# A change to a kernel

A Trainium2 kernel in Tile. Each change is traced through the code before it is run; then its result is given, and at the end why.

## The reference

~~~python
import numpy as np
def setup_inputs():
    m, k, n = 4096, 4096, 4096
    return {
        "a": np.random.randn(m, k).astype(np.float32),
        "b": np.random.randn(k, n).astype(np.float32),
    }
def reference(a: np.ndarray, b: np.ndarray) -> np.ndarray:
    x = np.matmul(a, b)
    return 0.5 * x * (1 + np.tanh(np.sqrt(2 / np.pi) * (x + 0.044715 * x**3)))
import ml_dtypes as _ml_dtypes
import numpy as _np
_setup_inputs, _reference = setup_inputs, reference
def setup_inputs():
    def given(v):
        return v.astype(_np.float32) if getattr(v, "dtype", None) == _np.float64 else v
    return {name: given(v) for name, v in _setup_inputs().items()}
def reference(**inputs):
    out = _reference(**inputs)
    one = not isinstance(out, (tuple, list))
    got = [_np.asarray(v).astype(t) for v, t in zip([out] if one else out, ['float32'])]
    return got[0] if one else tuple(got)
import numpy as _np_drawn
_drawn = setup_inputs
def setup_inputs():
    _np_drawn.random.seed(234168313)
    return _drawn()
~~~

## The kernel

This version passes the check below. Parts that the changes do not touch are left out, as marked.

~~~python
from contextlib import ExitStack
import concourse.bass as bass
import concourse.tile as tile
from concourse import mybir
from concourse._compat import with_exitstack
F32 = mybir.dt.float32
F16 = mybir.dt.float16
BF16 = mybir.dt.bfloat16
U32 = mybir.dt.uint32
I32 = mybir.dt.int32
ACT = mybir.ActivationFunctionType
ALU = mybir.AluOpType
# ... lines 13 to 22 left out
QPH = 4
# ... lines 24 to 36 left out
QUARTER_A = {"1": "11", "2": "12", "4": "22"}
QUARTER_B = {"1": "11", "2": "21", "3": "22"}
MADE = ("5", "6", "7", "4")
RAW = {"P1": "11", "P2": "21", "P3": "22"}
NAMES = ("P1", "P2", "P3", "P4", "P5", "P6", "P7")
BUSY = {"PE": 20.2, "DVE": 15.3, "ACT": 20.4, "POOL": 12.2, "SP": 5.0}
UNDER_WAY = {"POOL": [(0.68, 12.2)] * 4}
# ... lines 44 to 57 stand in the diff
    "full": 0.861, "double": 1.722, "half": 0.876, "wide": 0.983,
    "sum": 1.19, "sums": 2.28, "sum/2": 0.66, "turn": 1.26, "add": 0.68, "add16": 0.69, "small": 0.35, "stat": 2.2,
    "copy": 0.59, "gelu": 0.63, "zero": 0.33, "wide_copy": 2.0, "part": 0.42, "square": 1.06, "weigh": 0.76, "weigh0": 0.5,
    "POOL": 0.56, "SP": 0.4,
}
EVERY = {
    "sum": 1.14, "sums": 2.2, "sum/2": 0.62, "add": 0.605, "add16": 0.62, "copy": 0.49, "gelu": 0.54, "square": 0.955, "weigh": 0.75, "weigh0": 0.4,
    "part": 0.34, "turn": 1.2,
}
# ... lines 67 to 76 stand in the diff
    6: modes_of(m="P1 P2 P3 P4 P5 P6 P7"),
    7: modes_of(m="P1 P2 P3 P4 P5 P6 P7"),
    8: modes_of(m="P1 P2 P3 P4 P5 P6 P7"),
    9: modes_of(m="P1 P2 P3 P4 P5 P6 P7"),
    10: modes_of(m="P1 P2 P3 P4 P5 P6 P7"),
    11: modes_of(m="P1 P2 P3 P4 P5 P6 P7"),
    12: modes_of(m="P1 P2 P3 P4 P5 P6 P7"),
    13: modes_of(m="P1 P2 P3 P4 P5 P6 P7"),
    14: modes_of(m="P1 P2 P3 P4 P5 P6 P7"),
    15: modes_of(m="P1 P2 P3 P4 P5 P6 P7"),
}
# ... lines 88 to 103 stand in the diff
CAST_SLACK = 60.0
CAST_BACK = 9
SLACK2 = 22.0
FIRST_SLACK = 300.0
# ... lines 108 to 120 stand in the diff
LATE_B = {"1": "11", "2": "21", "3": "22", "4": "21", "5": "12", "6": "11", "7": "12"}
CHANGED_A = (1, 2, 3)
CHANGED_B = {(nb, name) for nb, pairs in ((0, (4, 10, 14)), (2, (6, 8, 12))) for name in NAMES
             if all(name in GROUPS[g] for g in pairs)}
BANKS = ((1, 0), (0, 2), (1, 1), (0, 3), (0, 0), (0, 1), (1, 2), (1, 3))
SPARES = {0: [14], 1: (6, 7), 2: (6, 7), 3: (6, 7)}
ENERGY = {0: (8, 9), 1: (4, 5), 2: (4, 5), 3: (4, 5)}
EARLY = ()
# ... lines 129 to 142 stand in the diff
        for tok in r:
            st = self.state.setdefault(tok, [[], [], None, ()])
            deps.update(st[0])
            st[1].append(o)
        for tok in w:
            st = self.state.setdefault(tok, [[], [], None, ()])
            if batch is not None and st[2] == batch and not [x for x in st[1] if x is not o]:
                deps.update(st[3])
                st[0].append(o)
                continue
            st[3] = set(st[0]) | {x for x in st[1] if x is not o}
            deps.update(st[3])
            st[0], st[1], st[2] = [o], [], batch
        deps.discard(o)
        o.deps, o.succ, o.key = deps, [], self.now + (slack if eng != "PE" else 0.0)
        for d in deps:
            d.succ.append(o)
        o.need = self.now + (max(slack, SLACK2) if eng != "PE" else 0.0)
        o.key, o.need = (x - EARLIER.get(o.n, 0.0) - lead for x in (o.key, o.need))
        o.left, o.ready = len(deps), 0.0
        self.ops.append(o)
        if eng == "PE":
            self.now += dur
        return o
    def halves(self, toks):
        toks = [self.alias.get(t[:2], t) for t in toks]
# ... lines 169 to 183 left out
    def next_move(self, until):
        while True:
            heads = self.head(self.moved)
            later = [rows[0][2] for rows in self.moving.values() if rows and rows[0][2] > self.moved + 1e-9]
            total = sum(x[3] for x in heads.values())
            step, done = min(later, default=1e30) - self.moved, None
            for q, x in heads.items():
                need = x[1] * total / x[3]
                if need <= step:
                    step, done = need, q
            if self.moved + step > until:
                step, done = until - self.moved, None
# ... lines 196 to 200 left out
            if done is not None:
                return self.moving[done].pop(0)[0], done
            if self.moved >= until:
                return None
    def schedule(self):
        self.keys()
        pe = [o for o in self.ops if o.eng == "PE"]
        engines = sorted({o.eng for o in self.ops} - {"PE"})
        free = {e: BUSY.get(e, 0.0) for e in engines + ["PE"]}
        ready = {e: [] for e in engines}
        self.moving = {q: [[None, x, t, 1.0] for x, t in rows] for q, rows in UNDER_WAY.items()}
# ... lines 212 to 217 stand in the diff
        def finish(o):
            for s in o.succ:
                s.left -= 1
                late = 0.0 if s.eng == o.eng and not o.size else LAG
                if o.size and s.eng in ("DVE", "ACT"):
# ... lines 223 to 228 stand in the diff
            if n_pe < len(pe) and not pe[n_pe].left:
                at = max(free["PE"], pe[n_pe].ready)
                best = "PE"
            for e in engines:
                if ready[e] and out.get(e, 0) < LANES:
                    t = max(free[e], min(o.ready for o in ready[e]))
# ... lines 235 to 237 left out
            if ended is not None:
                o, q = ended
                out[q] -= 1
                if o is not None:
                    o.end = self.moved + 0.4
# ... lines 243 to 245 left out
                continue
# ... lines 247 to 250 left out
            else:
                def rank(x):
                    return not x.size and x.front > n_pe + FRONT, x.key, x.n
                o = min((x for x in ready[best] if x.ready <= at), key=rank)
                if not o.size:
                    near = [
                        x for x in ready[best] if at < x.ready < at + o.dur
                        and (x.key < min(o.key, at + o.dur) or x.front <= n_pe + NEAR < o.front)
                    ]
                    if near:
                        o = min(near, key=rank)
                        at = max(at, o.ready)
                ready[best].remove(o)
            o.start = at
            free[best] = at + o.every
            n_done += 1
            if o.size:
                self.moving.setdefault(best, []).append([o, o.size, at + o.dur + BEGIN, o.weight])
                out[best] = out.get(best, 0) + 1
                continue
            o.end = at + o.dur
            finish(o)
        while (ended := self.next_move(1e29)) is not None:
# ... lines 274 to 281 stand in the diff
    _, N = b.shape
    NCHK = K // KC
    a_v = a.rearrange("(x mm) (c g r) -> c g mm x r", mm=Q, g=4, r=RUN)
    b_v = b.rearrange("(c p j) n -> c p j n", p=P, j=NJ)
    with ExitStack() as ctx:
        pool = ctx.enter_context(tc.tile_pool(name="gen", bufs=2))
        psum_pool = ctx.enter_context(tc.tile_pool(name="gps", bufs=2, space=bass.MemoryType.PSUM))
        with tc.For_i(0, N, NC) as n0:
# ... lines 290 to 292 left out
            for t in range(M // P):
                at = pool.tile([P, NCHK, NJ, P], BF16, name="gA", tag="gA")
                for c in range(NCHK):
# ... lines 296 to 300 left out
                    nc.vector.transpose(
                        at[:, c, :, :].rearrange("p j (mb q) -> p j mb q", q=Q),
                        s.rearrange("p mb (q j) -> p j mb q", j=NJ),
# ... lines 304 to 321 left out
):
# ... lines 323 to 352 left out
    def cell(x):
        if x < 16:
            t = b_phys[x // 4, x // 2 % 2].rearrange("p x y -> p (x y)")
        elif x < 24:
            t = sums[(x - 16) // 2]
        else:
            t = stages[(x - 24) // 2].rearrange("p x r -> p (x r)")
        return t[:, (x % 2) * CELL : (x % 2 + 1) * CELL]
# ... lines 361 to 395 left out
        dst = dst.bitcast(U32).rearrange("p jj (mb q) -> p jj mb q", q=Q)
# ... lines 397 to 400 left out
    def raw_b(nb, quad, slot, c, h=None):
        return raw_b_to(chunk(slot * 4 + 2 * c).rearrange("p (j n) -> p j n", n=NC), nb, quad, c, h)
    def raw_b_to(t, nb, quad, c, h=None):
# ... lines 404 to 417 left out
    def weigh_row(dst, src, to=None):
        nc.scalar.activation(src if to is None else to, src, ACT.Square, accum_out=dst)
    def weigh_first(quad, c, xs, to=None):
# ... lines 421 to 498 left out
    groups = []
    for mb, order in enumerate(ROWS):
        groups += [(mb, nb) for nb in order]
    LAST = len(groups) - 1
    def place(gi, i, ih, jh):
        mb, nb = groups[gi]
        r0 = ih * MH + mb * TM + i * P
        c0 = jh * NH + nb * NC
        return r0, c0
    before = {}
    for n, whats in ((0, "A11_0a B12_0a A11_0b B12_0b T11_0a T11_0r T11_0s W11_0"),):
        for what in whats.split():
            half = what[-1] == "0" and what != "A11_0"
            if what[0] == "W":
                before.setdefault(n, []).append((weigh_first, (what[1:3], int(what[4]), range(NX))))
                continue
# ... lines 515 to 521 left out
    def first_steps():
        warm()
        table = pool.tile([P, 1], F32, name="table", tag="table")
        nc.vector.memset(table[:, :], 0.0)
        nc.scalar.activation(table[:, :], table[:, :], ACT.Gelu_apprx_tanh)
        for n in range(N_DIRECT):
            for fn, args in before.get(n, ()):
# ... lines 529 to 534 stand in the diff
        return plan.add("PE", COST[cost], fn, r=r, w=[("p", s, i)])
    def dve(cost, fn, r, w, **kw):
        return plan.add("DVE", COST[cost], fn, r=r, w=w, every=EVERY.get(cost), **kw)
    def act(cost, fn, r, w, **kw):
        return plan.add("ACT", COST[cost], fn, r=r, w=w, every=EVERY.get(cost), **kw)
    def dma(queue, dst, src, r, w, what, **kw):
        eng = {"POOL": nc.gpsimd, "SP": nc.sync}[queue]
        if what == "unit":
            what = "fetch" if queue == "POOL" else "store"
        weight = WEIGHT.get(what, 1.0)
        return plan.add(queue, COST[queue], lambda: eng.dma_start(out=dst, in_=src), r=r, w=w, size=MOVE[what] * SPREAD,
                        weight=weight, **kw)
    def c(x):
        return ("c", x)
    taken = [0]
    def choice(n):
        taken[0] += 1
        return min(CHOICE.get(taken[0], 0), n - 1)
    def new_cell():
        return free_cells.pop(choice(len(free_cells)))
    def new_unit():
        got = []
        for _ in range(2):
            pairs = [k for k, x in enumerate(free_cells) if x ^ 1 in free_cells[:k]]
            x = free_cells[pairs[choice(len(pairs))]] & ~1
            free_cells.remove(x)
            free_cells.remove(x + 1)
            got += [x, x + 1]
        return got
# ... lines 564 to 590 left out
        elif f in lent:
# ... lines 592 to 596 left out
    UNIT, PIECE = {}, {}
    def unit(nb, name):
        if (nb, name) not in UNIT:
# ... lines 600 to 602 left out
    def piece(nb, name, p):
        if (nb, name, p) not in PIECE:
# ... lines 605 to 607 left out
    def store_unit(nb, name, q, x, after=(), slack=18.0):
        dma("SP", unit(nb, name)[:, q, :], cell(x), [c(x)], [("u", nb, name, q)], "unit", after=after, slack=slack)
# ... lines 610 to 631 left out
    def a_quarter(src, q):
        if src[0] == "raw":
            t = a_phys[src[1], q // 2].rearrange("p x y -> p (x y)")
            return t[:, (q % 2) * CELL : (q % 2 + 1) * CELL], [("a", src[1], q // 2, h) for h in (0, 1)]
        x = src[1][q]
        return cell(x), [c(x)]
# ... lines 638 to 644 left out
    def combine2(dst, wtok, x, y, op, cost="sum", after=(), slack=18.0):
        (xa, xt), (ya, yt) = x, y
        def fn():
            nc.vector.tensor_tensor(out=dst, in0=xa, in1=ya, op=ALU.add if op > 0 else ALU.subtract)
        return dve(cost, fn, [*xt, *yt], wtok, after=after, slack=slack)
    def copy_quarter(x, src, q):
        ap, toks = a_quarter(src, q)
        act("wide_copy", lambda: nc.scalar.copy(out=cell(x), in_=ap), toks, [c(x)])
    def block(cells, op, x, y, qs=range(QPH)):
        for q in qs:
            combine2(cell(cells[q]), [c(cells[q])], a_quarter(x, q), a_quarter(y, q), op)
# ... lines 656 to 662 left out
    def quarter_pe(s, i, a_op, b_cell, start):
        ap, at = a_op
        def fn():
            products(bank(s, i), ap, cell(b_cell), start, True, i)
        pe(s, i, fn, [*at, c(b_cell)])
    def quarters(s, a_of, b_of, fresh, done=None, used=None):
        def quarter(q):
            a_op, x = a_of(q), b_of(q)
            for i in range(RT):
                quarter_pe(s, i, a_op, x, fresh and q == 0)
                if q == QPH - 1 and done:
                    done(i)
            if used:
                used(q, x)
        return [lambda q=q: quarter(q) for q in range(QPH)]
    def unsplit(*args):
        run(quarters(*args))
    def run(*lists):
        for row in zip(*lists):
            for fn in row:
                fn()
# ... lines 684 to 688 left out
        z.first = z.last = True
# ... lines 690 to 696 left out
    def part_pe(z, p):
# ... lines 698 to 705 left out
        for r in range(2):
            i = 2 * h + r
            def fn(i=i, r=r):
# ... lines 709 to 720 left out
    def copy_part(dst, src, cost="part"):
# ... lines 722 to 785 left out
    def stages_of(z, done=None, ready=None):
        z.ready = ready
# ... lines 788 to 803 left out
    def made_here(unit_cells, release=lambda p: None, ends=lambda: None):
        def quarter(kw):
# ... lines 806 to 817 left out
        at = {"1": "11", "2": "21", "3": "22", "4": "21", "5": "11", "6": "11", "7": "12"}
# ... lines 819 to 827 left out
    def made_beside(unit_cells):
        got = {}
        def quarter(kw):
# ... lines 831 to 835 left out
        def put(p, x, y, old=None):
# ... lines 837 to 858 left out
    def fetch_whole(nb, name):
        cells = new_unit()
        first = (nb, name) in FROM_INPUT and (nb, name) not in UNIT
# ... lines 862 to 873 left out
    def made_split(nb, name):
        cells = fetch_whole(nb, name)
# ... lines 876 to 878 left out
    def made_stored(nb, name):
        cells = fetch_whole(nb, name)
        got = {}
        def quarter(kw):
# ... lines 883 to 915 left out
    def out_of(gi, i, ih, jh, f, later=None):
        t = sm(f)
        act("gelu", lambda: nc.scalar.activation(t, t, ACT.Gelu_apprx_tanh), [("f", f)], [("f", f)])
        if later is None:
            store_out(gi, i, ih, jh, f)
        else:
            later.append(lambda after: store_out(gi, i, ih, jh, f, after))
    def store_out(gi, i, ih, jh, f, after=()):
# ... lines 924 to 927 left out
    def out_from(gi, i, ih, jh, s):
        f = new_small()
        act("gelu", lambda: nc.scalar.activation(sm(f), bank(s, i), ACT.Gelu_apprx_tanh),
            [], [("f", f), ("p", s, i)])
        store_out(gi, i, ih, jh, f)
    def copy_out(s, i, f=None):
        f = new_small() if f is None else f
        act("copy", lambda: nc.scalar.copy(out=sm(f), in_=bank(s, i)), [], [("f", f), ("p", s, i)])
        return f
    def add_bank(f, s, i, g=None):
        g = f if g is None else g
        dve("add", lambda: nc.vector.tensor_tensor(out=sm(g), in0=bank(s, i), in1=sm(f), op=ALU.add),
            [("f", f)], [("f", g), ("p", s, i)])
        return g
    def into_bank(f, s, i):
        dve("add", lambda: nc.vector.tensor_tensor(out=bank(s, i), in0=bank(s, i), in1=sm(f), op=ALU.add),
            [("f", f)], [("p", s, i)])
# ... lines 945 to 947 left out
    def turn_quad(mb, quad, slot, pairs, own=False, after=()):
        ih, kh = int(quad[0]) - 1, int(quad[1]) - 1
        n = NX // 2
        t = rows[ih]
        for h in range(2):
            k = pairs[next_stage[0] % len(pairs)]
            next_stage[0] += 1
            s = chunk(k).rearrange("p (x r) -> p x r", r=CH * RUN)
            toks = [c(k), c(k + 1)]
            x0 = (ih * MH + mb * TM) // Q + h * n
            batch = (mb, quad, h)
            for g in range(4):
                dma("POOL", s[g * Q : (g + 1) * Q, :, :], a_v[kh, g, :, x0 : x0 + n, :], [], toks,
                    "raw_a", batch=batch, slack=TURN_SLACK if own else TURN3, after=after)
            for cc in range(CH):
                src = s.rearrange("p x (c r) -> p c x r", c=CH)[:, cc]
                x = slice(h * n, (h + 1) * n)
                dst, out_toks = a_rows(slot, cc, h)
                dve("turn", lambda dst=dst, x=x, src=src: transpose(dst, x, src), toks, out_toks,
                    slack=TURN_SLACK if own else TURN3)
            f = None if own else WEIGH_TO
            inplace = f is None
            for x in range(n):
                r = h * n + x
                act("weigh", lambda x=x, r=r, s=s, f=f: nc.scalar.activation(
                    s[:, x, :] if f is None else small[f].bitcast(F16)[:, : 2 * RUN], s[:, x, :], ACT.Square,
                    accum_out=t[:, kh, r : r + 1]),
                    [] if inplace else toks, [("rows", ih), *(toks if inplace else [("f", f)])],
                    batch=("w", mb, quad, h), slack=SLACK)
        if (mb, ih) in seen_rows:
            dve("small", lambda: nc.vector.tensor_reduce(
                out=stats["a"][:, (2 * mb + ih) * NX : (2 * mb + ih + 1) * NX],
                in_=t.rearrange("p k x -> p x k"), axis=AX.X, op=ALU.add,
            ), [("rows", ih)], [("sa", mb, ih)], slack=60.0)
        seen_rows.add((mb, ih))
    def load_raw(nb, quad, slot):
        got = []
        for cc in range(CH):
# ... lines 986 to 989 left out
    energy, kept_changed = {}, set()
    def cast_unit(nb, name, after=()):
        for cc in range(CH):
# ... lines 993 to 1000 left out
    def square(slot, nb, quad, xs=range(8), by_dve=False, lead=0.0):
        half = quad[1]
        for x in xs:
            cx = slot * 4 + x // 2
            src = cell(cx)[:, (x % 2) * W : (x % 2 + 1) * W]
            first = (nb, half) not in energy
            if first:
                f = energy[nb, half] = ENERGY[nb][int(half) - 1]
            else:
                f = spare(nb)
            t = small[f].bitcast(BF16)[:, :W]
            if by_dve:
                dve("sum/2", lambda t=t, src=src: nc.vector.tensor_tensor(out=t, in0=src, in1=src, op=ALU.mult),
                    [c(cx)], [("f", f)], slack=60.0, lead=lead)
            else:
                act("square", lambda t=t, src=src: nc.scalar.activation(t, src, ACT.Square), [c(cx)], [("f", f)],
                    slack=60.0, lead=lead)
            if not first:
                e = energy[nb, half]
                u = small[e].bitcast(BF16)[:, :W]
                dve("add16", lambda t=t, u=u: nc.vector.tensor_tensor(out=u, in0=u, in1=t, op=ALU.add),
                    [("f", f)], [("f", e)], slack=60.0, lead=lead)
    energy["n"] = 0
    checks = iter(range(2 * NNB))
    def weigh_b(nb):
        for half in "12":
            k, e = next(checks), energy[nb, half]
            f = spare(nb)
            def fn(k=k, e=e, f=f):
                t, u = small[e].bitcast(BF16)[:, :W], small[f].bitcast(BF16)[:, :W]
                pair_ = t.rearrange("p (e m) -> p e m", e=2)
                nc.vector.tensor_tensor(out=u[:, :NC], in0=pair_[:, 0, :], in1=pair_[:, 1, :], op=ALU.add)
                nc.vector.transpose(u[:, NC:], u[:, :NC])
                nc.vector.tensor_reduce(
                    out=stats["b"][:, k * NX : (k + 1) * NX],
                    in_=u[:, NC:].rearrange("p (x q) -> p x q", q=Q), axis=AX.X, op=ALU.add,
                )
            dve("stat", fn, [("f", e), ("w0",)], [("f", f), ("sb", k)], slack=60.0)
    SB, SA, ST = (18, 19, 20, 21), (22, 23, 16, 17), (12, 13, 14, 15)
    slots = {"a": dict(a_slot), "b": dict(b_slot1)}
    def raw(quad):
        return ("raw", slots["a"][quad])
    def blk(cells):
        return ("blk", cells)
    def slot_cells(slot):
        return tuple(slot * 4 + q for q in range(QPH))
# ... lines 1047 to 1072 left out
        got = {}
# ... lines 1074 to 1085 left out
    def fetch_of(nb, name, make):
        if (nb, name) in FROM_INPUT and (nb, name) not in UNIT:
            cells = fetch_whole(nb, name)
        elif not make:
            return (lambda q: fetch_unit(nb, name, q)), (lambda q, x: free_cells.append(x))
        else:
            cells = [fetch_unit(nb, name, q) for q in range(QPH)]
# ... lines 1093 to 1095 left out
    def c11_direct(gi, X, Y):
        def seed(i):
            act("copy", lambda: nc.scalar.copy(out=bank(Y, i), in_=bank(X, i)), [], [("p", X, i), ("p", Y, i)])
        return seed
    def raw_group(gi, keep_units, makes, fetch=(), next_nb=None, turn=None, pending=None, ends=None):
        cut = RAW_CUT.get(gi, "").split()
        mb, nb = groups[gi]
        X, Y = 0, 1
        sl = dict(slots["b"])
        s11, s12, s21, s22 = (slot_cells(sl[x]) for x in ("11", "12", "21", "22"))
        def keep_(name, cells, qs=range(QPH)):
            for q in qs:
                if name not in keep_units or (nb, name) in FROM_INPUT:
                    continue
                if (nb, name) in CHANGED_B and q < 2:
                    continue
                store_unit(nb, name, q, cells[q], behind.get((gi, name), ()))
                if (nb, name) in CHANGED_B:
                    kept_changed.add((nb, name))
                    t = new_cell()
                    combine2(cell(t), [c(t)], (cell(cells[q]), [c(cells[q])]), (cell(cells[q - 2]), [c(cells[q - 2])]), -1)
                    store_unit(nb, name, q - 2, t, behind.get((gi, name), ()))
                    free_cells.append(t)
# ... lines 1119 to 1136 left out
        first = quarters(X, lambda q: a_quarter(raw("11"), q), lambda q: s11[q], True, c11_direct(gi, X, Y), t1)
# ... lines 1138 to 1164 left out
        def t2(q, x):
            combine2(cell(s11[q]), [c(s11[q])], (cell(s22[q]), [c(s22[q])]), (cell(s11[q]), [c(s11[q])]), -1)
            keep_("P6", s11, (q,))
            block(s2, -1, blk(SA), raw("11"), (q,))
            combine2(cell(s21[q]), [c(s21[q])], (cell(s21[q]), [c(s21[q])]), (cell(s11[q]), [c(s11[q])]), -1)
            keep_("P4", s21, (q,))
# ... lines 1171 to 1179 left out
        def u2(i):
            u[i] = copy_out(X, i)
            if "P7" in cut:
                v[i] = new_small()
                add_bank(u[i], Y, i, v[i])
        def s4(q, x):
            block(s2, -1, raw("12"), blk(s2), (q,))
# ... lines 1187 to 1203 left out
        def here(cells):
# ... lines 1205 to 1209 left out
        def c12(i):
            f = v if v else u
            add_bank(f[i], Y, i)
            out_of(gi, i, 0, 1, f[i])
# ... lines 1214 to 1226 left out
        later_, after = None, lambda: load_next("22", "22")
        if "P7" in cut:
# ... lines 1229 to 1240 left out
            else:
                unsplit(Y, lambda q: a_quarter(blk(s2), q), lambda q: s22[q], True, c12)
                after()
        else:
            unsplit(X, lambda q: a_quarter(s3, q), lambda q: s12[q], False, u3)
            load_next("21", "12")
            if "P3" in cut:
                for i in range(RT):
                    add_bank(u[i], Y, i)
                if turn:
                    free_cells.extend(SB)
                run(p4(X, False, p4_out), third())
                if turn:
                    for x in SB:
                        free_cells.remove(x)
                p4_ends()
                load_next("12", "21")
            else:
                run(p4(X, False, p4_out))
                p4_ends()
                load_next("12", "21")
                unsplit(Y, lambda q: a_quarter(blk(s2), q), lambda q: s22[q], False, c12)
            after()
        if next_nb is not None:
            slots["b"] = {"11": sl["11"], "21": sl["12"], "12": sl["21"], "22": sl["22"]}
        if turn:
# ... lines 1267 to 1272 stand in the diff
        for x in EXTRA:
            free_cells.remove(x)
            for h in range(2):
                f = len(small)
                small.append(cell(x)[:, h * W : (h + 1) * W].bitcast(F32))
                drop_small(f)
                for r in range(2):
                    st = plan.state[("f", f, r)] = [[], [], None, ()]
                    for y in range(2):
                        old = plan.state.get(("c", x, y))
                        if old:
                            st[0] += old[0]
                            st[1] += old[1]
    at = {}
    def fill(name, op, x, y):
        for q in range(QPH):
# ... lines 1289 to 1301 stand in the diff
                        dma("POOL", dst, src, [], toks, "raw_b", batch=("bl", nb, name, cc))
                    for q in (2 * cc, 2 * cc + 1) if STORE_AT.get((nb, name)) == ga else ():
                        if cc or (nb, name) not in CHANGED_B:
                            store_unit(nb, name, q, cells[q])
                else:
                    for q in (2 * cc, 2 * cc + 1):
                        fetch_unit_to(nb, name, q, cells[q])
        on_hand.update((nb, name) for nb in nbs if STORE_AT.get((nb, name)) == ga)
        fetched_by[name] = [o for o in plan.ops[begun:] if o.eng == "POOL"]
        return got
    fetched_by = {}
    on_hand, carried = set(), []
    def late_pair(ga, turn):
        gs = sorted((ga, ga + 1), key=lambda g: groups[g][1] % 2 == 0)
        nbs = [groups[g][1] for g in gs]
        mb = groups[ga][0]
        last = ga + 1 == LAST
        fresh_block = groups[ga - 1][0] != mb
        def change(quads):
            for quad in quads if mb in CHANGED_A and fresh_block else ():
                (x, _), (y, toks) = (a_inner(at[quad], hk) for hk in ("11", "21"))
                combine2(y, toks, a_inner(at[quad], "11"), (y, toks), -1, slack=FILL_SLACK)
        change(("11",))
        source = {"P1": at["11"]}
# ... lines 1326 to 1365 left out
        def split_pair(name, done):
# ... lines 1367 to 1384 left out
            def part(p, r):
# ... lines 1386 to 1390 left out
                def fn():
# ... lines 1392 to 1576 left out
        if ga in PARK:
# ... lines 1578 to 1581 left out
        if ga in PARK:
# ... lines 1583 to 1595 left out
        got = []
# ... lines 1597 to 1602 left out
    def first_group():
        X, Y = 0, 1
        junk = stats["b"].bitcast(F16)
        S = {quad: slot_cells(b_slot[quad]) for quad in b_slot}
        place_a = {("21", 0): 26, ("12", 0): 24, ("22", 0): 18, ("11", 1): 26, ("21", 1): 22, ("22", 1): 24, ("12", 1): 26}
        def a_tok(quad, cc, hs=(0, 1)):
# ... lines 1609 to 1613 left out
        def load_a_(quad, cc, lead=0.0):
# ... lines 1615 to 1625 left out
        def plain_pe(quad, oa, ob, s, start):
            sa, sb = plain_operands(oa, ob)
            got = []
            for i in range(RT):
                def fn(i=i):
# ... lines 1631 to 1637 left out
        def half_pe(s, a_of, b_cells, start, by_q=False):
# ... lines 1639 to 1645 left out
            for i in range(RT):
                ops = [a_of(q) for q in (2, 3)]
                def fn(i=i, ops=ops):
                    for k in range(2):
                        products(bank(s, i), ops[k][0], cell(b_cells[k]), start and k == 0, k == 1, i)
                pe(s, i, fn, [*ops[0][1], *ops[1][1], c(b_cells[0]), c(b_cells[1])], "double")
                yield i
        def tb(dst, x, y, op=-1, **kw):
            for d, x_, y_ in zip(dst, x, y):
                combine2(cell(d), [c(d)], (cell(x_), [c(x_)]), (cell(y_), [c(y_)]), op, slack=FIRST_SUMS, **kw)
        outs = []
        def finish(f, i, ih, jh, s, add=True):
            if add:
                add_bank(f, s, i)
                out_of(0, i, ih, jh, f, outs)
# ... lines 1661 to 1663 left out
                r0, c0 = place(0, i, ih, jh)
                dma("SP", out[r0 : r0 + P, c0 : c0 + NC], sm(f), [("f", f)], [], "out")
        def send(n, after=()):
            for fn in outs[:n]:
                fn(after)
            del outs[:n]
# ... lines 1670 to 1675 stand in the diff
        load_b_("11", 0)
        load_a_("21", 0)
        plain_pe("11", "11", "11", X, True)
        square(b_slot["12"], 0, "12", range(4), SQ["12"])
        square(b_slot["11"], 0, "11", range(4), SQ["11"])
        load_a_("12", 0)
        load_b_("22", 0)
        for ks, ob in ((k21, "11"), (k22, "12")):
            first = plain_pe("21" if ob == "11" else "22", "21", ob, Y, True)
            for i in range(RT):
                copy_out(Y, i, ks[i])
        load_b_("21", 0)
        load_a_("22", 0, 395.0)
        plain_pe("12", "12", "22", Y, True)
        for i in range(RT):
            add_bank(k12[i], Y, i)
# ... lines 1692 to 1694 left out
        plain_pe("11", "12", "21", X, False)
        xs = views(20) + views(21)
        for i in range(RT):
            copy_out(X, i, xs[i])
# ... lines 1699 to 1701 left out
        plain_pe("21", "22", "21", Y, True)
        for i in range(RT):
            add_bank(k21[i], Y, i)
        plain_pe("22", "22", "22", Y, True)
        for i in range(RT):
            add_bank(k22[i], Y, i)
# ... lines 1708 to 1713 stand in the diff
        square(b_slot["11"], 0, "11", range(4, 8), lead=65.0)
        square(b_slot["12"], 0, "12", range(4, 8), lead=65.0)
        load_b_("21", 1)
# ... lines 1717 to 1722 stand in the diff
            combine2(cell(SA[q]), [c(SA[q])], (a21, toks), a_quarter(raw("22"), q), 1)
        tb(t1, S["12"][hi], S["11"][hi])
        keep_t("P5", t1, (2, 3), gate)
        for i in half_pe(Y, lambda q: a_quarter(blk(SA), q), t1, True, True):
            add_bank(k12[i], Y, i)
            add_bank(k22[i], Y, i)
        s2 = (22, 23)
        s2_of = lambda q: (cell(s2[q - 2]), [c(s2[q - 2])])
        for q in (2, 3):
            combine2(*s2_of(q), a_quarter(blk(SA), q), a_quarter(raw("11"), q), -1)
        tb(S["11"][hi], S["22"][hi], t1)
        for i in half_pe(X, s2_of, S["11"][hi], False, True):
            act("copy", lambda i=i: nc.scalar.copy(out=bank(Y, i), in_=bank(X, i)), [], [("p", X, i), ("p", Y, i)])
        for q in (2, 3):
            a21, toks = a_quarter(raw("21"), q)
            combine2(a21, toks, a_quarter(raw("11"), q), (a21, toks), -1)
        tb(S["12"][hi], S["22"][hi], S["12"][hi])
        keep_t("P7", S["12"][hi], (2, 3), (), EARLY_STORE)
        for i in half_pe(X, lambda q: a_quarter(raw("21"), q), S["12"][hi], False):
            finish(k22[i], i, 1, 1, X)
        send(1)
        tb(S["22"][lo], S["22"][lo], S["11"][lo])
        keep_t("P6", S["22"][lo], (0, 1), (), EARLY_STORE)
        for q in (2, 3):
            combine2(*s2_of(q), a_quarter(raw("12"), q), s2_of(q), -1)
# ... lines 1748 to 1760 left out
        first = load_raw(1, "11", slots["b"]["11"])
# ... lines 1762 to 1774 left out
        got = {quad: load_raw(1, quad, slots["b"][quad]) for quad in ("21", "12", "22")}
# ... lines 1776 to 1781 left out
    def final_checks():
# ... lines 1783 to 1790 left out
        stat = [("sa", mb, ih) for mb in range(NMB) for ih in range(2)] + [("sb", k) for k in range(2 * NNB)]
        dve("stat", lambda: gather(s), stat, [("seen",)])
        dma("SP", d[:, :], s[:, :], [("seen",)], [("seen_d",)], "tiny")
        for f in (0, 3):
            dma("SP", row[f], d.rearrange("(o p) f -> o p f", o=1)[:, :, f : f + 3], [("seen_d",)],
                [("f", fs[f])], "tiny")
        said.update(row=row, fs=fs, t=t, flag=flag)
    def final_answer():
        row, fs, t, flag = (said[x] for x in ("row", "fs", "t", "flag"))
        dve("stat", lambda: verdict(row, t, flag), [("f", fs[f]) for f in (0, 3)], [("flag",)],
            after=[o for o in plan.ops if o.eng == "PE"][-1:])
        free_small.extend(fs.values())
    def final_read():
# ... lines 1804 to 1806 left out
                flag[0:1, 0:1], min_val=0, max_val=1,
                skip_runtime_bounds_check_because="a comparison's result",
            )
        plan.add("ALL", 5.0, read, r=[("flag",)], after=[o for o in plan.ops if o.eng == "PE"][-1:])
    with tc.manual_schedule():
        nc.vector.memset(zeros[:, :], 0.0)
        first_steps()
# ... lines 1814 to 1820 stand in the diff
        at.update({"S1": blk(SA), "S2": blk(SB)})
        more_smalls()
        for x in TEMPS:
            free_cells.remove(x)
        temps.extend(TEMPS)
        for gi in range(N_RAW, LAST, 2):
            if gi + 1 == LAST:
                final_checks()
            late_pair(gi, TURNS.get(gi))
        plan.emit()
# ... lines 1831 to 1837 left out
def kernel(**inputs):
# ... lines 1839 to 1845 left out
    for name in _INS:
# ... lines 1847 to 1850 left out
        args.append(nc.dram_tensor(f"in_{name}_dram", a.shape, _mybir.dt.from_np(a.dtype), kind="ExternalInput").ap())
    for i, (shape, dtype) in enumerate(_OUTS):
        dt = _mybir.dt.from_np(_np.dtype(dtype))
        args.append(nc.dram_tensor(f"out_{i}_dram", shape, dt, kind="ExternalOutput").ap())
# ... lines 1855 to 1857 left out
    got = tuple(r.results[0][f"out_{i}_dram"] for i in range(len(_OUTS)))
    return got[0]
~~~

## The check

Each version is built for the chip and then run in the instruction-level simulator with its race detector on. The run must end, and the outputs must be finite and agree with the reference within bounds. A version can fail by a data race, a semaphore race, a deadlock, NaN or inf, wrong values, a read of memory that it has not written, or a refusal by the build. The simulator fills memory that was never written with NaN and refuses most reads of bytes that still belong to an earlier tile. Tile gives a tile its slot at its first write; tiles of one tag take their slots in the order in which the code first writes them, while other ready work may be reordered; a deadlock over slots is found when the kernel is built.

## Change 1, to the kernel above

~~~diff
--- before.py
+++ after.py
@@ -44,14 +44,14 @@
 LAG = 0.2
 MARGIN = 0.6
 LANES = 8
-BEGIN = 3.0
+BEGIN = 3.3
 SPREAD = 1.0
 MOVE = {
-    "store": 1.365, "fetch": 1.45, "quarter": 1.65, "piece": 1.3, "out": 0.74, "raw_a": 1.32, "raw_b": 0.655,
-    "raw_a0": 1.384, "raw_b0": 0.65, "tiny": 0.2, "out_half": 0.3,
+    "store": 1.345, "fetch": 1.38, "quarter": 1.6, "piece": 1.27, "out": 0.73, "raw_a": 1.3, "raw_b": 0.645,
+    "raw_a0": 1.363, "raw_b0": 0.64, "tiny": 0.2, "out_half": 0.3,
 }
 WEIGHT = {
-    "raw_a0": 1.31, "raw_b0": 1.06, "store": 1.71, "fetch": 2.42, "quarter": 2.16, "piece": 2.16, "raw_a": 1.11,
+    "raw_a0": 1.31, "raw_b0": 1.06, "store": 2.0, "fetch": 2.42, "quarter": 2.16, "piece": 2.16, "raw_a": 1.11,
     "raw_b": 1.06, "out": 1.05,
 }
 COST = {
@@ -67,10 +67,19 @@
 def modes_of(**kw):
     return {name: mode for mode, names in kw.items() for name in names.split()}
 CHOICE = {}
-EARLIER = {}
+EARLIER = {
+    103: -1431.5, 104: -1546, 105: -1175.5, 131: 75.5, 203: 442, 288: 12, 296: 6, 299: -2048, 301: -2014.5,
+    303: -1071.5, 392: 44.5, 665: 70.5, 678: 37, 683: 71, 687: 37, 696: 37, 752: 87, 811: 60.5, 853: 24, 856: 24,
+    859: 24, 895: 114, 947: 111, 955: 73, 974: 18, 989: 63, 1027: 22.5, 1058: 31.5, 1063: 31.5, 1071: 25.5, 1076: 24,
+    1083: 12, 1106: -2416, 1164: 20.5, 1186: 33.5, 1191: -33.5, 1206: -64, 1207: -64, 1208: -1050.5, 1209: -140.5,
+    1299: 6.5, 1300: -17224.5, 1305: 6.5, 1306: -17016, 1309: -1.5, 1384: 15, 1385: 15, 1502: 29.5, 1527: 28,
+    1528: 28, 1535: 28, 1549: 28, 1550: 28, 1555: 28, 1682: 24, 1698: 1.5, 1702: 41.5, 1753: 55, 1898: 6, 2430: 56,
+    2450: 23.5, 3456: 53,
+}
+HOLD = {1653: 1763, 1656: 1695, 1659: 1795, 1721: 1788, 1722: 1788, 2001: 2008}
 N_RAW = 4
 RAW_MAKES = {}
-RAW_CUT = {1: "P3", 2: "P7 P3", 3: "P3"}
+RAW_CUT = {1: 'P3', 2: 'P7 P3', 3: 'P3'}
 GROUPS = {
     4: modes_of(m="P1 P2 P3 P4 P5 P6 P7"),
     5: modes_of(m="P1 P2 P3 P4 P5 P6 P7"),
@@ -88,16 +97,17 @@
 SQ = {"12": True, "11": True, "22": False, "21": True}
 ROWS = ((0, 1, 2, 3), (3, 0, 1, 2), (3, 0, 1, 2), (3, 0, 1, 2))
 EXTRA = (13, 14, 15)
+STAY = ((3, 'P1'),)
 FROM_INPUT = ((0, 'P1'), (0, 'P2'), (0, 'P3'), (1, 'P2'), (1, 'P3'), (3, 'P3'))
-STORE_AT = {(0, 'P1'): 4, (0, 'P3'): 4, (0, 'P2'): 4, (1, 'P2'): 14}
+STORE_AT = {(0, 'P1'): 4, (0, 'P2'): 4, (0, 'P3'): 12}
 OWN = True
 WEIGH_TO = 14
-TURN3 = 30.0
+TURN3 = 10.0
 TEMPS = ()
 SLACK = 40.0
 TURN_PLAN = (("11", "11", "P1", None), ("21", "12", "S4", None), ("12", "S1", "P5", None), ("22", "S2", "next", "P1"))
 BEHIND = 2
-FRONT = 3
+FRONT = 6
 LEND = (2, 3)
 NEAR = 2
 CASTS = {(8, 'P2'): ((1, 'P3'),)}
@@ -108,13 +118,13 @@
 FIRST_SUMS = 60.0
 STORE_SLACK = 20.0
 EARLY_STORE = 5.0
-LOAD_LEAD = 10.0
+LOAD_LEAD = 0.0
 GATES = ("12", "22")
 LATER = 120.0
 LEAD12 = 0.0
 TURN_SLACK = 10.0
 FILL_SLACK = 15.0
-PARK = (6, 10, 14)
+PARK = (6, 10, 12, 14)
 TURNS = {6: 2, 10: 3}
 ORDER = "10 11 70 71 20 21 60 61 50 51 30 31 40 41"
 LATE_WHERE = {"1": "11", "2": "11", "3": "12", "4": "21", "5": "12", "6": "21", "7": "22"}
@@ -129,14 +139,14 @@
 EARLY_LAST = ("P4",)
 LAST_HALVES = True
 class Op:
-    __slots__ = ("n", "eng", "dur", "fn", "deps", "succ", "key", "left", "ready", "need", "front", "start", "end", "size", "weight", "every")
+    __slots__ = ("n", "eng", "dur", "fn", "deps", "succ", "key", "left", "ready", "need", "front", "start", "end", "size", "weight", "every", "frees")
 class Plan:
     def __init__(self):
         self.ops, self.state, self.now, self.alias = [], {}, BUSY["PE"], {}
     def add(self, eng, dur, fn, r=(), w=(), size=0, batch=None, after=(), slack=18.0, weight=1.0, every=None, lead=0.0):
         o = Op()
         o.every = dur if every is None else every
-        o.weight = weight
+        o.weight, o.frees = weight, []
         o.n, o.eng, o.dur, o.fn, o.size = len(self.ops), eng, dur, fn, size
         deps = set(after)
         r, w = self.halves(r), self.halves(w)
@@ -212,6 +222,9 @@
         self.moved = 0.0
         out = {e: len(self.moving.get(e, ())) for e in engines}
         n_pe, n_done = 0, 0
+        for n, h in HOLD.items():
+            self.ops[n].left += 1
+            self.ops[h].frees.append(self.ops[n])
         for o in self.ops:
             if not o.left and o.eng != "PE":
                 ready[o.eng].append(o)
@@ -223,6 +236,11 @@
                     late += MARGIN
                 s.ready = max(s.ready, o.end + late)
                 if not s.left and s.eng != "PE":
+                    ready[s.eng].append(s)
+            for s in o.frees:
+                s.left -= 1
+                s.ready = max(s.ready, o.end + LAG)
+                if not s.left:
                     ready[s.eng].append(s)
         while n_done < len(self.ops):
             best, at = None, 1e30
@@ -274,8 +292,16 @@
             ended[0].end = self.moved + 0.4
     def emit(self):
         self.schedule()
+        done = {}
         for o in sorted(self.ops, key=lambda o: (o.start, o.n)):
             o.fn()
+            done[o.n] = self.tc.nc.cur_bb.bb.instructions[-1]
+            if o.n in HOLD:
+                self.tc.add_manual_dep(
+                    done[o.n], done[HOLD[o.n]].name,
+                    mybir.DependencyInfo(mybir.DependencyClass.Sync, mybir.DependencyReason.DATA),
+                    reason="later",
+                )
 def general_path(tc, a, b, out):
     nc = tc.nc
     M, K = a.shape
@@ -529,6 +555,7 @@
                 fn(*args)
             plain(n)
     plan = Plan()
+    plan.tc = tc
     zeros = pool.tile([P, 1], F32, name="zero", tag="zero")
     free_cells, free_small = [], []
     def pe(s, i, fn, r, cost="full"):
@@ -1267,6 +1294,95 @@
             old = slots["a"]
             slots["a"] = {"11": old["21"], "12": old["11"], "21": old["12"], "22": old["22"]}
         return later_
+    resident = {}
+    def last_raw(gi, keep_units, turn, pending):
+        mb, nb = groups[gi]
+        X, Y = 0, 1
+        sl = dict(slots["b"])
+        s11, s12, s21, s22 = (slot_cells(sl[x]) for x in ("11", "12", "21", "22"))
+        stays = [x for x in ("P1", "P2") if (nb, x) in STAY]
+        both_stay = "P2" in stays
+        def keep_(name, cells, qs=range(QPH)):
+            for q in qs:
+                if name not in keep_units or (nb, name) in FROM_INPUT:
+                    continue
+                if (nb, name) in CHANGED_B and q < 2:
+                    continue
+                store_unit(nb, name, q, cells[q])
+                if (nb, name) in CHANGED_B:
+                    kept_changed.add((nb, name))
+                    t = new_cell()
+                    combine2(cell(t), [c(t)], (cell(cells[q]), [c(cells[q])]), (cell(cells[q - 2]), [c(cells[q - 2])]), -1)
+                    store_unit(nb, name, q - 2, t)
+                    free_cells.append(t)
+        def to(dst, x, y, q):
+            combine2(cell(dst[q]), [c(dst[q])], (cell(x[q]), [c(x[q])]), (cell(y[q]), [c(y[q])]), -1)
+        square(sl["11"], nb, "11")
+        keep_("P1", s11)
+        first = quarters(X, lambda q: a_quarter(raw("11"), q), lambda q: s11[q], True, c11_direct(gi, X, Y))
+        run(pending[0](), first)
+        pending[1]()
+        for q in range(QPH):
+            copy_quarter(SB[q], raw("21"), q)
+        for x in ST:
+            free_cells.remove(x)
+        turn_quad(turn, "11", raw("21"), (ST[0], ST[2]))
+        square(sl["12"], nb, "12")
+        for q in range(QPH):
+            to(s12, s12, s11, q)
+        keep_("P5", s12)
+        keep_("P2", s21)
+        square(sl["21"], nb, "21")
+        unsplit(Y, lambda q: a_quarter(raw("12"), q), lambda q: s21[q], False, lambda i: out_from(gi, i, 0, 0, Y))
+        square(sl["22"], nb, "22")
+        keep_("P3", s22)
+        def t2(q, x):
+            to(s12, s22, s12, q)
+            keep_("P6", s12, (q,))
+            block(SA, -1, blk(SA), raw("11"), (q,))
+            if not both_stay:
+                to(s21, s21, s12, q)
+                keep_("P4", s21, (q,))
+        unsplit(Y, lambda q: a_quarter(blk(SA), q), lambda q: s12[q], True, None, t2)
+        turn_quad(turn, "12", raw("11"), (ST[0], ST[2]))
+        weigh_b(nb)
+        u, v = {}, {}
+        def u2(i):
+            u[i] = copy_out(X, i)
+            v[i] = copy_out(Y, i)
+        def s4(q, x):
+            block(SA, -1, raw("12"), blk(SA), (q,))
+            if not both_stay:
+                to(s12, s12, s11, q)
+                keep_("P7", s12, (q,))
+        unsplit(X, lambda q: a_quarter(blk(SA), q), lambda q: s12[q], False, u2, s4)
+        turn_quad(turn, "21", raw("12"), (ST[0], ST[2]))
+        def c12(i):
+            add_bank(u[i], Y, i)
+            out_of(gi, i, 0, 1, u[i])
+        def t34(q, x):
+            if both_stay:
+                to(s22, s12, s11, q)
+                keep_("P7", s22, (q,))
+                to(s12, s21, s12, q)
+                keep_("P4", s12, (q,))
+        unsplit(Y, lambda q: a_quarter(blk(SA), q), lambda q: s22[q], False, c12, t34)
+        s7, s4_ = (s22, s12) if both_stay else (s12, s21)
+        if not both_stay:
+            free_cells.extend(s22)
+        def c22(i):
+            add_bank(v[i], X, i)
+            out_of(gi, i, 1, 1, v[i])
+        unsplit(X, lambda q: a_quarter(blk(SB), q), lambda q: s7[q], False, c22)
+        free_cells.extend(s7)
+        unsplit(X, lambda q: a_quarter(raw("22"), q), lambda q: s4_[q], False, lambda i: out_from(gi, i, 1, 0, X))
+        turn_quad(turn, "22", raw("22"), (ST[0], ST[2]))
+        free_cells.extend(s4_)
+        resident[nb, "P1"] = s11
+        if both_stay:
+            resident[nb, "P2"] = s21
+        old = slots["a"]
+        slots["a"] = {"11": old["21"], "12": old["11"], "21": old["12"], "22": old["22"]}
     temps = []
     parked = [[dram_pool.tile([P, NC], F32, name="park", tag=f"park{s}{i}") for i in range(RT)] for s in range(2)]
     def more_smalls():
@@ -1289,13 +1405,22 @@
             dst, toks = a_quarter(at[name], q)
             combine2(dst, toks, a_quarter(at[x], q), a_quarter(at[y], q), op, slack=FILL_SLACK)
     def whole_pair(ga, nbs, name):
-        a, b = new_unit(), new_unit()
-        got = [[a[2 * s], a[2 * s] + 1, b[2 * s], b[2 * s] + 1] for s in range(2)]
+        here = [resident.pop((nb, name), None) for nb in nbs]
+        if any(here):
+            a = new_unit()
+            got = [list(x) if x else a for x in here]
+        else:
+            a, b = new_unit(), new_unit()
+            got = [[a[2 * s], a[2 * s] + 1, b[2 * s], b[2 * s] + 1] for s in range(2)]
         begun = len(plan.ops)
         for cc in range(CH):
             for s, nb in enumerate(nbs):
                 cells = got[s]
-                if (nb, name) in FROM_INPUT and (nb, name) not in on_hand:
+                if here[s]:
+                    for q in (2 * cc, 2 * cc + 1) if STORE_AT.get((nb, name)) == ga else ():
+                        if cc or (nb, name) not in CHANGED_B:
+                            store_unit(nb, name, q, cells[q])
+                elif (nb, name) in FROM_INPUT and (nb, name) not in on_hand:
                     t = wide_of(cells[2 * cc])
                     toks = [c(cells[2 * cc]), c(cells[2 * cc + 1])]
                     for dst, src in raw_b_to(t, nb, RAW[name], cc):
@@ -1670,6 +1795,9 @@
         def keep_t(name, cells, qs, after=(), slack=STORE_SLACK):
             for q, x in zip(qs, cells):
                 store_unit(0, name, q, x, after, slack=slack)
+        def keep_raw(name, cells, qs):
+            if (0, name) not in FROM_INPUT:
+                keep_t(name, cells, qs, (), STORE_SLACK)
         k12, k21, k22 = (KEPT[q] for q in ("12", "21", "22"))
         spares_1 = views(10) + views(11)
         SPARES[0][:] = [14, *spares_1]
@@ -1708,6 +1836,9 @@
         square(b_slot["22"], 0, "22", range(4), SQ["22"])
         square(b_slot["21"], 0, "21", range(4), SQ["21"])
         lo, hi = slice(0, 2), slice(2, 4)
+        keep_raw("P1", S["11"][lo], (0, 1))
+        keep_raw("P3", S["22"][lo], (0, 1))
+        keep_raw("P2", S["21"][lo], (0, 1))
         tb(S["11"][lo], S["12"][lo], S["11"][lo])
         tb(S["12"][lo], S["22"][lo], S["12"][lo])
         gate = load_a_("12", 1)[-1:]
@@ -1717,6 +1848,9 @@
         keep_t("P7", S["12"][lo], (0, 1), gate, EARLY_STORE)
         for i in half_pe(X, lambda q: a_quarter(raw("11"), q), S["11"][hi], True):
             add_bank(xs[i], X, i)
+        keep_raw("P1", S["11"][hi], (2, 3))
+        keep_raw("P3", S["22"][hi], (2, 3))
+        keep_raw("P2", S["21"][hi], (2, 3))
         t1 = (18, 19)
         for q in (2, 3):
             a21, toks = a_quarter(raw("21"), q)
@@ -1814,7 +1948,7 @@
         ends = first_group()
         pending = raw_group(1, NAMES, RAW_MAKES.get(1, ()), next_nb=2, ends=ends)
         pending = raw_group(2, NAMES, RAW_MAKES.get(2, ()), next_nb=3, pending=pending)
-        raw_group(3, NAMES, (), turn=1, pending=pending)
+        last_raw(3, NAMES, 1, pending)
         free_cells.extend(ST)
         free_small.extend((4, 5, 6, 7, 14))
         at.update({quad: raw(quad) for quad in ("11", "12", "21", "22")})
~~~

### Trace

1. The diff, hunk by hunk.
 - `BEGIN`, `MOVE`, `WEIGHT`, `EARLIER`, `TURN3`, `FRONT`, `LOAD_LEAD`: numbers of the planner.
 - `HOLD`: six extra edges between plan ops, used in `schedule` and `emit`. `frees` and `plan.tc` serve it.
 - `STAY`: names (3, "P1") as staying on chip; `last_raw` reads it only for `both_stay`. `STORE_AT`: (0, "P3") moves from 4 to 12; (1, "P2") goes.
 - `PARK` gains 12, touching the `parked` DRAM tiles.
 - `last_raw` replaces `raw_group(3, ...)`: cells of the four B slots, SA, SB, ST, the A slots, PSUM sets X and Y, smalls.
 - `whole_pair` takes resident cells. `keep_raw` adds calls in `first_group`.

2. Planner numbers. `EARLIER` enters only as `o.key, o.need = (x - EARLIER.get(o.n, 0.0) - lead ...)`. Keys rank ops that are already ready; readiness comes from `left` and `deps`. A value of -17224.5 makes an op late, not early. `MOVE` and `BEGIN` shift simulated ends. Emission sorts by start, and an op starts after its dependencies end, so program order stays a legal order of the plan. Tile then derives the semaphores from that order. No correctness rests on these numbers.

3. `HOLD`. Could an edge close a cycle? `self.ops[n].left += 1` and `self.ops[h].frees.append(self.ops[n])` delay n, for example 1653 until 1763 ends. In `emit`, `done[HOLD[o.n]]` must already exist: n starts at or after h's end plus `LAG`, and the sort is by start, so h comes first. The manual edge goes from the later instruction to the earlier one's name, and thus agrees with program order. A stuck plan would need op h to wait for op n, by dependencies, by the fixed order of the PE ops or through another `HOLD` edge. Op numbers cannot be mapped to code from the printed lines. All six n precede their h by 7 to 139 ops, so a path is conceivable but not shown. If n were a PE op, `ready[s.eng]` would have no key "PE"; that too is not shown. This stays a small open risk.

4. `frees` double append: in `finish`, `left` reaches zero once, in either loop, so n enters `ready` once. `frees` is set to `[]` in `add` and listed in `__slots__`.

5. `last_raw`, arithmetic by quarter. Let T1=B12-B11, T2=B22-T1, T3=B22-B12, S1=A21+A22, S2=S1-A11, S3=A11-A21, S4=A12-S2. `first` puts A11·B11 in X, and `seed` copies X to Y. Y then adds raw "12" times s21, giving C11, sent by `out_from`. Before that, `to(s12, s12, s11, q)` made T1. Y starts fresh with SA (S1) times s12 (T1). After quarter q, `t2` makes s12 = s22 - s12 = T2, SA = S1 - A11 = S2, s21 = B21 - T2. X adds S2·T2; `u2` copies X to u and Y to v. `s4` makes SA = A12 - S2 = S4 and s12 = T2 - B11 = T3. Y adds S4·B22, and u + Y is C12. X adds SB·T3; v + X is C22. X adds A22·(B21 - T2), which is C21. All four agree, provided SB holds S3.

6. Does SB hold S3? `copy_quarter(SB[q], raw("21"), q)` copies the A slot. In `first_group` the upper quarters get `combine2(a21, toks, a_quarter(raw("11"), q), (a21, toks), -1)`, so slot "21" becomes A11 - A21 = S3. The lower quarters lie in left-out lines. The upper ones settle the meaning of the slot. S1 in SA is likewise formed there as raw "21" plus raw "22". Whether group 2 leaves SA alone is partly left out; its printed `block(s2, -1, blk(SA), raw("11"), (q,))` reads SA as S1 and writes s2.

7. Seeded accumulation on Y. `seed` is a ScalarE write, and the C11 product runs with fresh False. The Trainium skill (PSUM page) says such a matmul accumulates where `has_written` is set and that ScalarE writes do not change the bit. Y's bits are set by earlier products: the last starting matmul in each bank covers the whole bank. The seed is therefore added to. The bank accesses share token ("p", s, i), which orders ACT and PE.

8. Overwriting of A slots. `turn_quad(turn, "11", raw("21"), ...)` comes after the SB copies, the last readers of slot "21". "12" goes into raw "11" after `t2` has read raw "11". "21" goes into raw "12" after `s4` has read it. "22" goes into raw "22" after the C21 product. The final `slots["a"]` maps 11 to old 21, 12 to old 11, 21 to old 12, as written. Could the tuple argument be wrong for `a_rows`? `TURN_PLAN` names "S1" and "S2", which `at` maps to `blk(...)` tuples, so tuples are its likely diet; `a_rows` itself is left out.

9. Cells. `for x in ST: free_cells.remove(x)` needs 12..15 free after `pending[1]()`. The caller afterwards runs `free_cells.extend(ST)`, which was there for the old turn too, so the contract is unchanged on the outside. `keep_` calls `new_cell` only for `CHANGED_B`, whose nb are 0 and 2; group 3 has nb 3. Cells s22, then s12, then s21 are freed, each after its last planned reader; s11 is not freed. Plan tokens order a later writer after those readers.

10. Smalls. u and v take RT each, as the "P7" cut path already did with `copy_out` and `new_small`. `out_from` takes one more per block at C21, after u and v have gone out. Index 14 is the scratch of `weigh` and is returned later by `free_small.extend`. The count is not printed in full.

11. Squares. s12 is squared before T1 overwrites it; s21 and s22 before `t2`. `weigh_b(nb)` follows all four, so both energies are complete. The sums go to `stats["b"]` for the next index of `checks`. Nothing in the printed lines squares nb 3 elsewhere.

12. Resident P1. Group 4 is (1, 3), group 5 (1, 0). For `whole_pair` with "P1", `here` has s11 for nb 3 and None for nb 0; `got` is [s11, a]. The branch `if here[s]` skips the load, and its cells still hold B11, since no line of `last_raw` writes s11. Pair alignment holds: a slot begins at a multiple of 4. Cells taken total four new plus four held, as before.

13. `STORE_AT` and `keep_raw`. (0, "P3") at pair 4 now loads from the input without entering `on_hand`, so pair 8 loads it from the input again rather than from an unwritten unit. At 12 it is stored and never needed afterwards. (1, "P2") was stored only in the last pair; dropping it leaves the input load. All three raw names of nb 0 are in `FROM_INPUT`, so `keep_raw` adds nothing.

14. `PARK` with 12. The blocks under `if ga in PARK` are left out. The `parked` tiles are reused per pair already at 6, 10 and 14, two pairs apart; 12 and 14 are adjacent, and Tile orders accesses to a tile. No fault is shown.

15. Weighing. The arithmetic, the slot order and the reuse of cells all hold. The riskiest new access is the read of resident s11 in `late_pair`; it is closed by the absence of s11 from every free list until `resident.pop`. The remainder is hidden bookkeeping: `HOLD` numbers and PARK 12. The forecast is a pass, and if not, a stop in the build or the plan.

Verdict before the run: it passes the check (chance of passing: 77 in 100).

### Result

The version passed the check. It also gave the right result on a Trainium2 chip.

## Why change 1 passed

A near version gave wrong values:

~~~text
output 0 (4096, 4096): relative error 6.274e-01 (under 2e-2 is asked for); farthest at (3656, 1957): 799.6992797851562 for -0.0
~~~

From that version to this one (the hunks that bear on the fault; 15 others are left out):

~~~diff
--- before.py
+++ after.py
@@ -1316,5 +1342,5 @@
             block(SA, -1, blk(SA), raw("11"), (q,))
             if not both_stay:
-                to(s21, s12, s21, q)
+                to(s21, s21, s12, q)
                 keep_("P4", s21, (q,))
         unsplit(Y, lambda q: a_quarter(blk(SA), q), lambda q: s12[q], True, None, t2)
~~~

The near version breaks at the operand order of the third sum in `t2`. When it runs, s12 holds T2 = B22 - B12 + B11. `to(dst, x, y, q)` writes x - y, so `to(s21, s21, s12, q)` gives B21 - T2, and adding A22 times that to X yields C21.

The near version has `to(s21, s12, s21, q)`, which is T2 - B21. The sign of the last C21 product flips, and `keep_("P4", s21, (q,))` stores the flipped unit for later row blocks.

The message fits. Row 3656 lies in the lower half and column 1957 in the left half, so the point is in C21. With four blocks of 512 per half, it is mb 3, nb 3: group 12, which likely fetched the stored unit.

An estimate (not run) with C21 wrong for nb 3 in all four row blocks, one sixteenth of the output, gives a relative error near 0.628, against 6.274e-01 printed. Since `STAY` holds only (3, 'P1'), `both_stay` is False and this branch runs. The deciding rule is algebra from the code.

The trace in hindsight. The forecast was right. Step 5 decided it: it carried s21 = B21 - T2 into the C21 product, the very place where the near version fails. Step 3 is false in "7 to 139 ops": the gaps are 110, 39, 136, 67, 66 and 7, so 7 to 136. The run settles the doubts on `HOLD` in step 3, on the small count in step 10 and on `PARK` 12 in step 14. Steps 6, 8 and 14 rested partly on left-out lines: the lower S3 quarters, `a_rows` and the parking blocks.

To carry over. When a block-product schedule is rewritten with in-place differences, expand every operand symbolically, with the helper's x - y order, down to each output quadrant; follow any operand that is also stored into the groups that fetch it.
